# A change to a kernel

A Trainium2 kernel in Tile for eight cores. Each change is traced through the code before it is run; then its result is given, and at the end why.

## The inputs

From the reference program:

~~~python
D_MODEL = 1024
BATCH = 1
SEQ = 2048
DEPTH = 1
CTX_LEN = 256
GRID_W = 64
MIX_W = 2 * D_MODEL
SSD_W = MIX_W // 2
HY_W = MIX_W - SSD_W
SSD_HEADDIM = 64
SSD_HEADS = SSD_W // SSD_HEADDIM
SSD_GROUPS = 2
SSD_STATE = 128
SSD_CONV = 3
CHUNK = 128
HY_CONV = 3
HY_EMB = 33
HY_BANDS = (HY_EMB - 1) // 2
HY_FILT_W = 64
HY_TARGET = 1e-2
HY_FAST_PCT = 0.3
HY_SLOW_PCT = 1.5
HY_MIN_DECAY = math.log(HY_TARGET) / HY_SLOW_PCT
HY_MAX_DECAY = math.log(HY_TARGET) / HY_FAST_PCT
EPS = 1e-6
XBC_W = SSD_W + 2 * SSD_GROUPS * SSD_STATE
COL_ZS = 0
COL_XBC = COL_ZS + SSD_W
COL_DT = COL_XBC + XBC_W
COL_ZH = COL_DT + 2 * SSD_HEADS
COL_HY = COL_ZH + HY_W
IN_W = COL_HY + 3 * HY_W
kernel_name = 'hymba_ssd_hyena_prefix_dit'
~~~

The reference program's inputs, by name, type and shape, before any split over the cores:

~~~text
x: bfloat16 [1, 2048, 1024]
c: bfloat16 [1, 1024]
ctx: bfloat16 [1, 256, 1024]
c_ctx: bfloat16 [1024]
norm_w: bfloat16 [1, 1024]
ada_w: bfloat16 [1, 1024, 3072]
ada_b: bfloat16 [1, 3072]
w_in: bfloat16 [1, 1024, 6688]
ssd_conv_w: bfloat16 [1, 3, 1536]
ssd_conv_b: bfloat16 [1, 1536]
dt_bias: bfloat16 [1, 2, 16]
a_log: bfloat16 [1, 2, 16]
d_skip: bfloat16 [1, 2, 16]
hy_conv_w: bfloat16 [1, 3, 3072]
hy_conv_b: bfloat16 [1, 3072]
filt_w1: bfloat16 [1, 33, 64]
filt_b1: bfloat16 [1, 64]
filt_w2: bfloat16 [1, 64, 64]
filt_b2: bfloat16 [1, 64]
filt_w3: bfloat16 [1, 64, 64]
filt_b3: bfloat16 [1, 64]
filt_w4: bfloat16 [1, 64, 2048]
filt_freq: bfloat16 [1, 64]
hy_bias: bfloat16 [1, 1024]
gnorm_w: bfloat16 [1, 2048]
w_out: bfloat16 [1, 2048, 1024]
final_norm_w: bfloat16 [1024]
~~~

## The kernel

This version passes the check below. Parts that the changes do not touch are left out, as marked.

~~~python
import math
import numpy as np
import concourse.bass as bass
from concourse import mybir
import concourse.tile as tile
from concourse.libnrt import CoreAddress, logical_to_physical_core_id, get_dma_mask_from_physical
BF = mybir.dt.bfloat16
F32 = mybir.dt.float32
AF = mybir.ActivationFunctionType
OP = mybir.AluOpType
ALL = [list(range(8))]
EPS = 1e-6
W8 = ("core_a", "core_b", "hbm")
C_ZS, C_XBC, C_DT, C_ZH, C_HY = 0, 1024, 2560, 2592, 3616
def input_shard_spec():
    return {
        "x": (None, W8, None),
        "ctx": (None, W8, None),
        "ada_w": (None, None, W8),
        "ada_b": (None, W8),
        "dt_bias": (None, None, W8),
        "a_log": (None, None, W8),
        "d_skip": (None, None, W8),
        "hy_bias": (None, W8),
    }
def fft_consts():
# ... lines 27 to 29 left out
    kk = np.arange(32)
# ... lines 31 to 49 left out
    R = np.zeros((128, 64))
    I = np.zeros((128, 64))
# ... lines 52 to 70 left out
    G = np.zeros((2, 64, 2, 32))
    for m in range(2):
        G[m, :, m, :] = G1.reshape(64, 32)
    G = G.reshape(2, 64, 2, 8, 2, 2).transpose(0, 1, 4, 2, 3, 5)
    return (F1.reshape(128, 256), Mu.reshape(128, -1), Mi.reshape(128, -1),
            sp.reshape(128, -1), G.reshape(128, 64))
def perm_positions():
    j, m, n1 = np.meshgrid(np.arange(16), np.arange(4), np.arange(32), indexing="ij")
    return (64 * n1 + 4 * j + m).reshape(-1)
def kernel(tc, ins, outs):
    nc = tc.nc
    out = outs[0]
    V, A, P, T = nc.vector, nc.scalar, nc.gpsimd, nc.tensor
    pid = nc.partition_id()
# ... lines 85 to 88 left out
    L = 2048
# ... lines 90 to 118 left out
    with ExitStack() as es:
# ... lines 120 to 126 left out
        def sb(shape, dt, name):
            return cp.tile(shape, dt, name=name, tag=share.get(name, name))
        def wt(shape, dt, tag, bufs=2):
            return wk.tile(shape, dt, name=tag, tag=tag, bufs=bufs)
        def ps(tag, shape=(128, 512), dt=F32, bufs=None):
            if tag == "yT":
                return pp.tile(list(shape), dt, name="yT", tag="yT", bufs=2)
            return pp.tile(list(shape), dt, name=tag, tag="ps", bufs=6)
        SY, AC, PO = nc.sync, nc.scalar, nc.gpsimd
        class gated:
            def __init__(self, on):
                self.on = on
            def __enter__(self):
                state["gate"] = self.on
            def __exit__(self, *a):
                state["gate"] = None
        state = {"gate": None}
        sync_dma = SY.dma_start
        def ld(**kw):
            i = sync_dma(**kw)
            if state["gate"] is not None:
                a, b = (getattr(q, "ins", q) for q in (i, state["gate"]))
                tc.add_manual_dep(a, b.name, mybir.DependencyInfo(mybir.DependencyClass.Sync, mybir.DependencyReason.SCHED_ONLY), reason="gate")
            return i
        ada_w = sb([128, 8, 384], BF, "ada_w")
        xl = sb([128, 2, 1024], BF, "xl")
        cl = sb([32, 1024], BF, "cl")
        cvec = sb([128, 2, 8], BF, "cvec")
        adab = sb([128, 3], BF, "adab")
        nw = sb([128, 8], BF, "nw")
        fw1 = sb([33, 64], BF, "fw1")
        fw23 = sb([64, 2, 64], BF, "fw23")
        fb = sb([64, 4], BF, "fb")
        feat = sb([33, 256], F32, "feat")
        mk = sb([128, 5, 128], BF, "mk")
        ident = mk[:, 4, :]
        ngt = sb([128, 17], F32, "ngt")
        dl = sb([128, 128], F32, "dl")
        AC.dma_start(out=cvec[:, 0, :], in_=ins["c"][0].rearrange("(k p) -> p k", p=128))
        SY.dma_start(out=cvec[:, 1, :], in_=ins["c_ctx"][:].rearrange("(k p) -> p k", p=128))
        SY.dma_start(out=ada_w[:], in_=ins["ada_w"][0].rearrange("(k p) c -> p k c", p=128))
        PO.dma_start(out=cl[:], in_=ins["ctx"][0])
        AC.dma_start(out=adab[:], in_=ins["ada_b"][0].rearrange("(i p) -> p i", p=128))
        SY.dma_start(out=xl[:], in_=ins["x"][0].rearrange("(t p) d -> p t d", p=128))
        PO.dma_start(out=fw1[:], in_=ins["filt_w1"][0])
        for i, nme in enumerate(["filt_b1", "filt_b2", "filt_b3", "filt_freq"]):
            PO.dma_start(out=fb[:, i:i + 1], in_=ins[nme][0].unsqueeze(1))
        PO.dma_start(out=fw23[:, 0, :], in_=ins["filt_w2"][0])
        PO.dma_start(out=fw23[:, 1, :], in_=ins["filt_w3"][0])
        SY.dma_start(out=mk[:].rearrange("p a b -> p (a b)"), in_=d_mask[:, :])
        SY.dma_start(out=feat[:], in_=d_feat[:, bass.ds(pid * 256, 256)])
        SY.dma_start(out=ngt[:], in_=d_negt[:, :])
        SY.dma_start(out=dl[:], in_=d_delta[0:1, bass.ds(pid * 128, 128)].broadcast_to([128, 128]))
        SY.dma_start(out=nw[:], in_=ins["norm_w"][0].rearrange("(k p) -> p k", p=128))
        scw = sb([128, 3], BF, "scw")
        scb = sb([128, 1], BF, "scb")
        hcw = sb([128, 3, 3], BF, "hcw")
        hcb = sb([128, 3], BF, "hcb")
        dtb = sb([128, 2, 2], BF, "dtb")
        alg = sb([128, 2, 2], BF, "alg")
# ... lines 187 to 189 left out
        csp = sb([128, 2, 128], BF, "csp")
        fw4 = sb([64, 2, 128], BF, "fw4")
        w4r = ins["filt_w4"][0].rearrange("e (u c) -> e u c", u=2)
        w_in = ins["w_in"][0].rearrange("(k p) c -> p k c", p=128)
        skp = sb([1, 128], BF, "skp")
# ... lines 195 to 199 left out
        def ldw(name, col, eng):
            w = cp.tile([128, 8, 128], BF, name=name, tag="w", bufs=4)
            ld(out=w[:], in_=w_in[:, :, bass.ds(pid * 128 + col, 128)])
            return w
        w_dt = sb([128, 8, 2, 2], BF, "w_dt")
        w_dta = sb([128, 8, 32], BF, "w_dta")
        def f32(src, shape, name):
            o = sb(shape, F32, name)
            V.tensor_copy(o[:], src[:])
            return o
        neghalf = sb([128, 2], F32, "neghalf")
        V.memset(neghalf[:], -0.5)
        def rsqrt_mean(dst, ssum, n, np_=128):
            w = ssum.shape[-1]
            V.tensor_scalar(dst, ssum, 1.0 / n, EPS, OP.mult, OP.add)
            P.tensor_tensor(dst, dst, neghalf[0:np_, 0:w], OP.pow)
        svec = sb([128, 8, 2], BF, "svec")
        ad = sb([128, 3, 2], F32, "ad")
        adg = sb([128, 8, 6], F32, "adg")
        asc = sb([128, 8, 2], F32, "asc")
        ss = sb([128, 2], F32, "ss")
        ssc = sb([32, 1], F32, "ssc")
        junk = sb([128, 1024], BF, "junk")
        rx = sb([128, 2], F32, "rx")
        rc = sb([32, 1], F32, "rc")
        xn = sb([128, 2, 1024], BF, "xn")
        src0 = sb([128, 8, 160], BF, "src0")
        src1 = sb([128, 8, 128], BF, "src1")
        xg0 = xp.tile([128, 8, 8, 160], BF, name="xg0", offset=0)
        xg1 = xp.tile([128, 8, 8, 128], BF, name="xg1", offset=20480)
        sc1 = sb([64, 1], F32, "sc1")
        sc2 = sb([64, 3], F32, "sc2")
        MAGIC = 1.5 * 2.0 ** 23
        h3 = sb([64, 256], BF, "h3")
        h3g = sb([64, 8, 256], BF, "h3g")
        win = sb([128, 16, 128], BF, "win")
        ENG = mybir.EngineType
        with tc.manual_schedule(engines={ENG.DVE, ENG.Activation}):
            A.activation(svec[:].rearrange("p k i -> p i k"), cvec[:], AF.Silu)
            adps = ps("mm")
            for i in range(3):
                for kk in range(8):
                    T.matmul(adps[:, 2 * i:2 * i + 2], ada_w[:, kk, 128 * i:128 * i + 128], svec[:, kk, :], start=kk == 0, stop=kk == 7)
            ad_i = V.tensor_tensor(ad[:], adps[:, 0:6].rearrange("p (i j) -> p i j", i=3), adab[:].unsqueeze(2).broadcast_to([128, 3, 2]), OP.add)
            with tc.collective(replica_groups=ALL, shared_outs=[adg[:]], sems=1) as cc:
                inc = cc.remote_dma_broadcast_einops(adg[:], ad[:].rearrange("p i j -> p (i j)"), remote_sem=cc.sems[0], repeat="R p f -> S p R f")
                cc.wait_inc(cc.sems[0], inc, acquire=[adg[:]])
            adv = adg[:].rearrange("p r (i j) -> p (r i) j", i=3)
            with gated(ad_i):
                ld(out=w_bc[:], in_=w_in[:, :, C_XBC + 1024:C_XBC + 1536])
                for i in range(4):
                    ld(out=bcw[:, i, 0:3], in_=ins["ssd_conv_w"][0].rearrange("t c -> c t")[1024 + 128 * i:1152 + 128 * i, :])
                ld(out=bcw[:, :, 3], in_=ins["ssd_conv_b"][0][1024:1536].rearrange("(i c) -> c i", c=128))
                ld(out=scw[:], in_=ins["ssd_conv_w"][0].rearrange("t c -> c t")[bass.ds(pid * 128, 128), :])
                ld(out=scb[:], in_=ins["ssd_conv_b"][0].unsqueeze(1)[bass.ds(pid * 128, 128), :])
                for i in range(3):
                    ld(out=hcw[:, i, :], in_=ins["hy_conv_w"][0].rearrange("t c -> c t")[bass.ds(pid * 128 + 1024 * i, 128), :])
                ld(out=hcb[:], in_=ins["hy_conv_b"][0].rearrange("(i c) -> c i", i=3)[bass.ds(pid * 128, 128), :])
                ld(out=fw4[:], in_=w4r[:, :, bass.ds(pid * 128, 128)])
                ld(out=w_dta[:], in_=w_in[:, :, C_DT:C_DT + 32])
            A.activation(junk[0:32, :], cl[:], AF.Square, accum_out=ssc[:])
            A.activation(junk[:], xl[:, 0, :], AF.Square, accum_out=ss[:, 0:1])
            junk2 = sb([128, 1024], BF, "cn")
            V.scalar_tensor_tensor(junk2[:], xl[:, 1, :], 1.0, xl[:, 1, :], OP.mult, OP.mult, accum_out=ss[:, 1:2])
            rsqrt_mean(rc[:], ssc[:], 1024, 32)
            rsqrt_mean(rx[:], ss[:], 1024)
            fw1f = f32(fw1, [33, 64], "fw1f")
            fbf = f32(fb, [64, 4], "fbf")
            V.tensor_scalar(sc1[:], fbf[:, 3:4], 1.0 / (2 * math.pi), None, OP.mult)
            V.tensor_scalar(sc2[:], fbf[:, 0:3], sc1[:], None, OP.mult)
            fw23f = f32(fw23, [64, 2, 64], "fw23f")
            state["cur"] = feat
            def layer(l):
                zp = ps("mm", (64, 256))
                T.matmul(zp[:], fw1f[:] if l == 0 else fw23f[:, l - 1, :], state["cur"][:], start=True, stop=True)
                yv = wt([64, 256], F32, "t1")
                rv = wt([64, 256], F32, "t2")
                V.tensor_scalar(yv[:], zp[:], sc1[:], sc2[:, l:l + 1], OP.mult, OP.add)
                V.tensor_scalar(rv[:], yv[:], MAGIC, MAGIC, OP.add, OP.subtract)
                V.tensor_tensor(yv[:], yv[:], rv[:], OP.subtract)
                hn = h3 if l == 2 else wt([64, 256], F32, "E")
                A.activation(hn[:], yv[:], AF.Sin, scale=6.283185)
                state["cur"] = hn
            for i in range(2):
                V.tensor_scalar(xn[:, i, :], xl[:, i, :], rx[:, i:i + 1], None, OP.mult)
            cn = sb([32, 1024], BF, "cnn")
            V.tensor_scalar(cn[:], cl[:], rc[:], None, OP.mult)
            layer(0)
            tpc = ps("tp", (128, 8, 32), BF)
            tps = []
            for t2 in range(2):
                tps.append([ps("tp", (128, 4, 128), BF) for _ in range(2)])
                for kk in range(8):
                    T.transpose(tps[t2][kk // 4][:, kk % 4, :], xn[:, t2, 128 * kk:128 * kk + 128], ident)
                if t2 == 0:
                    for kk in range(8):
                        T.transpose(tpc[:, kk, :], cn[:, 128 * kk:128 * kk + 128], mk[0:32, 4, 0:32])
            V.scalar_tensor_tensor(asc[:], adv[:, 8:16, :], 1.0, nw[:].unsqueeze(2).broadcast_to([128, 8, 2]), OP.add, OP.mult)
            def modulate(dst, src, kk, eng):
                if eng is V:
                    return V.tensor_scalar(dst, src, asc[:, kk, 0:1], adv[:, kk, 0:1], OP.mult, OP.add)
                return A.activation(dst, src, AF.Identity, scale=asc[:, kk, 0:1], bias=adv[:, kk, 0:1])
            ctm = wt([128, 8, 32], F32, "t1")
            for q in range(4):
                modulate(src0[:, q, 32:160], tps[0][0][:, q, :], q, V)
                modulate(src0[:, 4 + q, 32:160], tps[0][1][:, q, :], 4 + q, A)
            V.tensor_tensor(ctm[:], tpc[:], asc[:, :, 1:2].broadcast_to([128, 8, 32]), OP.mult)
            last_src0 = V.tensor_tensor(src0[:, :, 0:32], ctm[:], adv[:, 0:8, 1:2].broadcast_to([128, 8, 32]), OP.add)
            with gated(last_src0):
                w_xs = ldw("w_xs", C_XBC, SY)
            layer(1)
            for q in range(4):
                last_src = modulate(src1[:, q, :], tps[1][0][:, q, :], q, V)
                modulate(src1[:, 4 + q, :], tps[1][1][:, q, :], 4 + q, A)
            layer(2)
        with tc.collective(replica_groups=ALL, shared_outs=[xg0[:], xg1[:], h3g[:]], sems=3) as cc:
            inc = cc.remote_dma_broadcast_einops(xg0[:].rearrange("p r k t -> p r (k t)"), src0[:].rearrange("p k t -> p (k t)"), remote_sem=cc.sems[0], repeat="R p f -> S p R f")
            inc1 = cc.remote_dma_broadcast_einops(xg1[:].rearrange("p r k t -> p r (k t)"), src1[:].rearrange("p k t -> p (k t)"), remote_sem=cc.sems[1], repeat="R p f -> S p R f")
            inc2 = cc.remote_dma_broadcast_einops(h3g[:], h3[:], remote_sem=cc.sems[2], repeat="R p f -> S p R f")
            cc.wait_inc(cc.sems[0], inc, acquire=[xg0[:]])
            cc.wait_inc(cc.sems[1], inc1, acquire=[xg1[:]])
            cc.wait_inc(cc.sems[2], inc2, acquire=[h3g[:]])
        with gated(last_src):
            ld(out=skp[:], in_=ins["hy_bias"][0:1, :])
            ld(out=dtb[:], in_=ins["dt_bias"][:].broadcast_to([128, 2, 2]))
            ld(out=alg[:], in_=ins["a_log"][:].broadcast_to([128, 2, 2]))
            ld(out=cF1[:], in_=d_F1[:, :])
            ld(out=csp[:].rearrange("p a b -> p (a b)"), in_=d_sp[:, :])
            for d in range(2):
                ld(out=w_dt[:, :, d, :], in_=w_in[:, :, bass.ds(pid * 2 + C_DT + 16 * d, 2)])
            for h in range(2):
                ld(out=dsk[64 * h:64 * h + 64, :], in_=ins["d_skip"][:, :, h].broadcast_to([64, 2]))
            ld(out=gw[:], in_=ins["gnorm_w"][0].rearrange("(i c) -> c i", i=2)[bass.ds(pid * 128, 128), :])
        h3v = h3g[:].rearrange("p r (a b) -> p (r a) b", a=2)
        bc_in32 = sb([128, 8, 300], F32, "bc_in")
        bc_in = bc_in32[:].bitcast(BF)
        bc32 = sb([128, 8, 300], F32, "bc")
        bc = bc32[:].bitcast(BF)
        xcg = sb([128, 8, 256], BF, "xcg")
        ones = sb([128, 128], BF, "ones")
        V.memset(ones[:], 1.0)
        fw4sd = sb([64, 2, 128], BF, "fw4sd")
        dgc = sb([128, 4, 3, 128], BF, "dgc")
        with tc.issue_after(last_src.ins):
            bcwf = f32(bcw, [128, 4, 4], "bcwf")
            hcwf = f32(hcw, [128, 3, 3], "hcwf")
            hcbf = f32(hcb, [128, 3], "hcbf")
            scwf = f32(scw, [128, 3], "scwf")
            scbf = f32(scb, [128, 1], "scbf")
            V.tensor_tensor(fw4sd[:, 0, :], fw4[:, 0, :], fw4[:, 1, :], OP.add)
            V.tensor_tensor(fw4sd[:, 1, :], fw4[:, 0, :], fw4[:, 1, :], OP.subtract)
            for q in range(4):
                for t3 in range(3):
                    V.tensor_scalar(dgc[:, q, t3, :], ident, scwf[:, t3:t3 + 1] if q == 0 else hcwf[:, q - 1, t3:t3 + 1], None, OP.mult)
        def flat(ap):
            return ap.rearrange("p a b -> p (a b)")
        hold = {}
        def g_bc():
            cvs = []
            cvb = sb([128, 4, 4, 64], F32, "cvb")
            def fin(i):
                A.activation(bc_in[:, 4 * (i % 2), 256 * (i // 2):256 * (i // 2) + 256], flat(cvs[i]), AF.Silu)
            for i in range(4):
                g, isc = i % 2, i // 2
                o = ps("mm", (128, 288))
                for kk in range(8):
                    T.matmul(o[:, 0:160], w_bc[:, kk, 128 * i:128 * i + 128], src0[:, kk, :], start=kk == 0, stop=kk == 7)
                for kk in range(8):
                    T.matmul(o[:, 160:288], w_bc[:, kk, 128 * i:128 * i + 128], src1[:, kk, :], start=kk == 0, stop=kk == 7)
                cv = cvb[:, i]
                cvs.append(cv)
                pv = o[:, 32:288].rearrange("p (r t) -> p r t", t=64)
                A.activation(cv, pv, AF.Identity, bias=bcwf[:, i, 3:4], scale=bcwf[:, i, 1:2])
                V.scalar_tensor_tensor(cv[:, :, 1:64], pv[:, :, 0:63], bcwf[:, i, 0:1], cv[:, :, 1:64], OP.mult, OP.add)
                V.scalar_tensor_tensor(cv[:, :, 0:63], pv[:, :, 1:64], bcwf[:, i, 2:3], cv[:, :, 0:63], OP.mult, OP.add)
                V.tensor_copy(bc_in[:, 4 * g, 512 + 32 * isc:544 + 32 * isc], o[:, 0:32])
                with tc.issue_after(last_src.ins):
                    V.tensor_copy(bc_in[:, 4 * g, 576 + 4 * isc:580 + 4 * isc], bcw[:, i, :])
                for j in range(4 * i, 4 * i + 4):
                    A.activation(win[:, j, :], dl[:], AF.Exp, scale=ngt[:, j:j + 1])
                yield
            od = ps("mm", (128, 2, 32))
            for t2 in range(2):
                for kk in range(8):
                    l = src1[:, kk, :] if t2 else src0[:, kk, 32:160]
                    T.matmul(od[:, t2, :], l, w_dta[:, kk, :], start=kk == 0, stop=kk == 7)
                V.tensor_copy(bc_in32[:, :, 292 + 4 * t2:296 + 4 * t2].rearrange("p s (d h) -> p s d h", d=2),
                              od[:, t2, :].rearrange("p (d s h) -> p s d h", d=2, h=2))
            for i in range(4):
                fin(i)
            seen = sb([1, 2], BF, "seen")
            xc_i = P.tensor_copy(seen[:], xg0[0:1, 0, 0, 0:2])
            for g in range(2):
                with tc.issue_after((xc_i if g else last_src).ins):
                    hold["last_bc"] = V.tensor_copy(bc_in[:, 4 * g + 1:4 * g + 4, 0:584], bc_in[:, 4 * g, 0:584].unsqueeze(1).broadcast_to([128, 3, 584]))
            with tc.collective(replica_groups=ALL, shared_outs=[bc32[:]], sems=1, stream="b") as cc:
                inc = cc.remote_dma_broadcast_einops(bc32[:], bc_in32[:], remote_sem=cc.sems[0], rearrange="R p S f -> S p R f")
                cc.wait_inc(cc.sems[0], inc, acquire=[bc32[:]])
            yield
        def Bc(ch):
            return bc[:, ch // 2, 128 * (ch % 2):128 * (ch % 2) + 128]
        def Cc(ch):
            return bc[:, ch // 2, 256 + 128 * (ch % 2):384 + 128 * (ch % 2)]
        HH = sb([128, 2, 32, 128], BF, "H")
        Hr, Hi = HH[:, 0], HH[:, 1]
        def g_fwd(XT, res):
            As = wt([128, 32, 2, 64], BF, "big8", bufs=2)
            Asv = As[:].rearrange("p b r (j m) -> p j (b r) m", j=16)
            for j2 in range(8):
                o = ps("mm", (128, 2, 256))
                for jj in range(2):
                    T.matmul(o[:, jj, :], XT[:, 2 * j2 + jj, :], cF1[:], start=True, stop=True)
                src = o[:].rearrange("p j (q m) -> p j q m", m=4)
                if j2 % 2:
                    A.activation(Asv[:, 2 * j2:2 * j2 + 2], src, AF.Copy)
                else:
                    V.tensor_copy(Asv[:, 2 * j2:2 * j2 + 2], src)
                if j2 % 2:
                    yield
            A2 = wt([128, 32, 128], BF, "big8", bufs=2)
            for b8 in range(4):
                o = ps("tp", (128, 8, 128), BF)
                for b in range(8):
                    T.transpose(o[:, b, :], As[:, 8 * b8 + b].rearrange("p r n -> p (r n)"), ident)
                V.tensor_copy(A2[:, 8 * b8:8 * b8 + 8, :], o[:])
                yield
            res.append(A2)
        def g_filt():
            sdf = sb([128, 2, 16, 128], BF, "sdf")
            sf, df = sdf[:, 0], sdf[:, 1]
            for j2 in range(8):
                hp = ps("mm", (128, 2, 2, 128))
                for jj in range(2):
                    T.matmul(flat(hp[:, jj]), h3v[:, 2 * j2 + jj, :], flat(fw4sd[:]), start=True, stop=True)
                V.tensor_tensor(sdf[:, :, 2 * j2:2 * j2 + 2, :].rearrange("p u j c -> p j u c"), hp[:],
                                win[:, 2 * j2:2 * j2 + 2, :].unsqueeze(2).broadcast_to([128, 2, 2, 128]), OP.mult)
                if j2 == 0:
                    h0 = ps("mm", (1, 128))
                    T.matmul(h0[:], h3v[:, 0, 0:1], fw4[:, 0, :], start=True, stop=True)
                    V.tensor_tensor(sf[0:1, 0, :], h0[:], skp[:], OP.add)
                    V.tensor_copy(df[0:1, 0, :], h0[:])
                if j2 % 2:
                    yield
            for XT, H, which in ((sf, Hr, 0), (df, Hi, 1)):
# ... lines 444 to 446 left out
                for b4 in range(8):
                    o = ps("mm", (128, 4, 128))
                    for bb in range(4):
                        b = 4 * b4 + bb
                        if b == 0:
                            T.matmul(o[:, bb, :], csp[:, which, :], A2[:, b, :], start=True, stop=True)
                            continue
                        T.matmul(o[0:64, bb, :], cMu[:, b, 64 * which:64 * which + 64], A2[:, b, :], start=True, stop=True)
                    if b4 == 0:
                        A.activation(H[:, 0, :], o[:, 0, :], AF.Copy, scale=1.0 - 2 * which)
                    lo = 0 if b4 else 1
                    if which == 0 or b4 % 2 == 0:
                        V.tensor_scalar(H[0:64, 4 * b4 + lo:4 * b4 + 4, :], o[0:64, lo:4], 1.0 - 2 * which, None, OP.mult)
                    else:
                        A.activation(H[0:64, 4 * b4:4 * b4 + 4, :], o[0:64], AF.Copy, scale=1.0 - 2 * which)
                    if b4 % 4 == 3:
                        lo = 1 if b4 == 3 else 16
                        SY.dma_start(out=H[64:128, lo:4 * b4 + 4, :], in_=H[0:64, lo:4 * b4 + 4, :])
                    if b4 % 2:
                        yield
        def proj(w, c, rh):
            o = ps("mm", (128, 512))
            for kk in range(8):
                if c == 0:
                    rhs = xg0[:, 4 * rh:4 * rh + 4, kk, 32:160]
                else:
                    rhs = xg1[:, 4 * rh:4 * rh + 4, kk, :]
                T.matmul(o[:], w[:, kk, :], rhs, start=kk == 0, stop=kk == 7)
            return o
        def tview(tl, c, rh):
            return tl[:, 1024 * c + 512 * rh:1024 * c + 512 * rh + 512]
        def g_conv(w, q, fin):
            pend = None
            def conv(c, rh, yb):
                o2 = ps("mm", (128, 8, 64))
                T.matmul(o2[:], dgc[:, q, 1, :], yb[:], start=True, stop=False, skip_group_check=True)
                T.matmul(o2[:, :, 1:64], dgc[:, q, 0, :], yb[:, :, 0:63], start=False, stop=False, skip_group_check=True)
                T.matmul(o2[:, :, 0:63], dgc[:, q, 2, :], yb[:, :, 1:64], start=False, stop=True, skip_group_check=True)
                fin(c, rh, flat(o2[:]))
            for c in range(2):
                for rh in range(2):
                    o = proj(w, c, rh)
                    yb = wt([128, 8, 64], BF, "yb", bufs=3)
                    A.activation(flat(yb[:]), o[:], AF.Copy)
                    if pend:
                        conv(*pend)
                    pend = (c, rh, yb)
                    yield
            conv(*pend)
            yield
        def g_gate(w, dst):
            for c in range(2):
                for rh in range(2):
                    o = proj(w, c, rh)
                    A.activation(tview(dst, c, rh), o[:], AF.Silu)
                    yield
        def tok(tl, ch):
            off = 1024 * (ch % 2) + 128 * (ch // 2)
            return tl[:, off:off + 128]
# ... lines 506 to 509 left out
        cpar = sb([128, 2, 4], F32, "cpar")
        dt = sb([128, 18, 4], F32, "dt")
        dn = sb([128, 18, 4], F32, "dn")
        aneg = sb([128, 4], F32, "aneg")
        abf = sb([128, 18, 4], BF, "abf")
        te = sb([128, 18, 4], F32, "te")
        ee = sb([128, 18, 4], F32, "ee")
        dec = sb([128, 18, 4], F32, "dec")
        eev = ee[:].rearrange("p c (d h) -> p c d h", d=2)
        gwf = sb([128, 2], F32, "gwf")
        dsum = sb([128, 1], F32, "dsum")
        def g_dt():
            P.tensor_copy(xcg[:].rearrange("p k (r t) -> p k r t", r=8), xg0[:, :, :, 0:32].rearrange("p r k t -> p k r t"))
            with tc.issue_after(hold["last_bc"].ins):
                V.tensor_copy(gwf[:], gw[:])
                V.tensor_tensor(dsum[:], dsk[:, 0:1], dsk[:, 1:2], OP.add)
            yield from g_conv(w_xs, 0, lambda c, rh, o: A.activation(tview(xs, c, rh), o, AF.Silu, bias=scbf[:]))
            dtp = ps("mm", (128, 2, 4))
            for m in range(2):
                for kk in range(8):
                    T.matmul(dtp[:, m, :], xcg[:, kk, 128 * m:128 * m + 128], w_dt[:, kk].rearrange("p d h -> p (d h)"), start=kk == 0, stop=kk == 7)
            bias = dtb[:].rearrange("p d h -> p (d h)")
            V.tensor_tensor(dt[:, 16:18], dtp[:], bias.unsqueeze(1).broadcast_to([128, 2, 4]), OP.add)
            V.tensor_tensor(dt[:, 0:16].rearrange("p (r t) e -> p r t e", t=2), bc32[:, :, 292:300].rearrange("p r (t e) -> p r t e", t=2),
                            bias.unsqueeze(1).unsqueeze(1).broadcast_to([128, 8, 2, 4]), OP.add)
            V.tensor_scalar(dn[:], dt[:], -1.0, None, OP.mult)
            V.tensor_tensor(dn[:], dt[:], dn[:], OP.min)
            o = ps("mm", (128, 256))
            for kk in range(8):
                T.matmul(o[:], w_xs[:, kk, :], xcg[:, kk, :], start=kk == 0, stop=kk == 7)
            V.tensor_copy(craw[:].rearrange("p i (r t) -> p i r t", r=8), bc[:, :, 512:576].rearrange("p r (i t) -> p i r t", i=2))
            V.tensor_copy(cpar[:].rearrange("p i t -> p (i t)"), bc[:, 0, 576:584])
            cvs = []
            for src, w0, w1, w2, b in ((o[:], scwf[:, 0:1], scwf[:, 1:2], scwf[:, 2:3], scbf[:]),
                                       *((craw[:, i, :], cpar[:, i, 0:1], cpar[:, i, 1:2], cpar[:, i, 2:3], cpar[:, i, 3:4]) for i in range(2))):
                cv = wt([128, 256], F32, "cvx", bufs=3)
                A.activation(cv[:], src, AF.Identity, bias=b, scale=w1)
                V.scalar_tensor_tensor(cv[:, 1:256], src[:, 0:255], w0, cv[:, 1:256], OP.mult, OP.add)
                V.scalar_tensor_tensor(cv[:, 0:255], src[:, 1:256], w2, cv[:, 0:255], OP.mult, OP.add)
                cvs.append(cv)
            yield
            for cv, dst in zip(cvs, (xsc[:], BCc[:, 0, :], BCc[:, 1, :])):
                A.activation(dst, cv[:], AF.Silu)
            A.activation(dn[:], dn[:], AF.Exp)
            A.activation(aneg[:], alg[:].rearrange("p d h -> p (d h)"), AF.Exp)
            A.activation(dn[:], dn[:], AF.Ln, bias=1.0)
            V.scalar_tensor_tensor(dt[:], dt[:], 0.0, dn[:], OP.max, OP.add)
            V.scalar_tensor_tensor(abf[:], dt[:], -1.0, aneg[:].unsqueeze(1).broadcast_to([128, 18, 4]), OP.mult, OP.mult)
            yield
            cum = ps("mm", (128, 5, 72))
            ab2 = abf[:].rearrange("p c e -> p (c e)")
            for i, m in enumerate([mk[:, 2, :], mk[:, 3, :], mk[:, 0, :], mk[:, 1, :], ones[:]]):
                T.matmul(cum[:, i, :], m, ab2, start=True, stop=True)
            cmv = cum[:].rearrange("p i (c d h) -> p i c d h", d=2, h=2)
            tev = te[:].rearrange("p c (d h) -> p c d h", d=2)
            for d in range(2):
                A.activation(tev[:, :, d, :], cmv[:, d, :, d, :], AF.Exp)
                A.activation(eev[:, :, d, :], cmv[:, 2 + d, :, d, :], AF.Exp)
            A.activation(dec[:].rearrange("p c e -> p (c e)"), cum[:, 4, :], AF.Exp)
            yield
        def g_states():
            xdt = hold["xdt"] = sb([128, 16, 2, 128], BF, "xdt")
            stt = hold["stt"] = sb([128, 18, 256], BF, "stt")
            xdc = sb([128, 2, 2, 128], BF, "xdc")
            pend = None
            def fin(c0, n, bt, xe):
                for q2 in range(0, n, 2):
                    so = ps("ss", (128, 2, 256))
                    for q in range(2):
                        T.matmul(so[:, q, :], bt[:, q2 + q, :], xe[:, q2 + q, :], start=True, stop=True)
                    A.activation(stt[:, c0 + q2:c0 + q2 + 2, :], so[:], AF.Copy)
            for grp in ([16, 17], [0, 1, 2, 3], [12, 13, 14, 15], [4, 5, 6, 7], [8, 9, 10, 11]):
                n, c0 = len(grp), grp[0]
                xt = ps("tp", (128, 4, 2, 128), BF)
                for q, ch in enumerate(grp):
                    if ch < 16:
                        xc, bcc = tok(xs, ch), Bc(ch)
                    else:
                        xc, bcc = xsc[:, 128 * (ch - 16):128 * (ch - 15)], BCc[:, 0, 128 * (ch - 16):128 * (ch - 15)]
                    T.transpose(xt[:, q, 0, :], xc, ident)
                    T.transpose(xt[:, q, 1, :], bcc, ident)
                bt = wt([128, 4, 128], BF, "bt", bufs=2)
                V.tensor_copy(bt[:, 0:n], xt[:, 0:n, 1, :])
                xd = xdc[:] if c0 == 16 else xdt[:, c0:c0 + n]
                for d in range(2):
                    V.tensor_tensor(xd[:, :, d, :].rearrange("p c (h q) -> p c h q", h=2),
                                    xt[:, 0:n, 0, :].rearrange("p c (h q) -> p c h q", h=2),
                                    dt[:, c0:c0 + n, 2 * d:2 * d + 2].unsqueeze(3).broadcast_to([128, n, 2, 64]), OP.mult)
                xe = wt([128, 4, 256], BF, "am", bufs=2)
                P.tensor_tensor(xe[:, 0:n].rearrange("p c (e q) -> p (c e) q", e=4), xd.rearrange("p c d (h q) -> p (c d h) q", h=2),
                                te[:, c0:c0 + n].rearrange("p c e -> p (c e)").unsqueeze(2).broadcast_to([128, 4 * n, 64]), OP.mult)
# ... lines 601 to 605 left out
            fin(*pend)
            hold["hpv"] = stt
            orders = [[16, 17] + list(range(16)), [17, 16] + list(range(15, -1, -1))]
            prevs = [stt[:, orders[d][0], 128 * d:128 * d + 128] for d in range(2)]
            for n in range(1, 18):
                for d in range(2):
                    ch, prev = orders[d][n], prevs[d]
                    if n < 17:
                        nxt = wt([128, 128], F32, f"st{d}", bufs=3)
                        for h in range(2):
                            hs, dc = slice(64 * h, 64 * h + 64), dec[:, ch, 2 * d + h:2 * d + h + 1]
                            V.scalar_tensor_tensor(nxt[:, hs], prev[:, hs], dc, stt[:, ch, 128 * d + 64 * h:128 * d + 64 * h + 64], OP.mult, OP.add)
                    if ch < 16:
                        P.tensor_copy(stt[:, ch, 128 * d:128 * d + 128], prev)
# ... lines 620 to 622 left out
        def g_gb():
            gb.append(sb([128, 1024], BF, "gb"))
            for hf in range(2):
                o = ps("mm")
                dg = wt([128, 4, 128], BF, "t1")
                with tc.issue_after(hold["last_bc"].ins):
                    V.tensor_tensor(dg[:], ident.unsqueeze(1).broadcast_to([128, 4, 128]), adv[:, 16 + 4 * hf:20 + 4 * hf, 0:1].broadcast_to([128, 4, 128]), OP.mult)
                T.matmul(o[:], ones[:], flat(dg[:]), start=True, stop=True)
                A.activation(gb[0][:, 512 * hf:512 * hf + 512], o[:], AF.Copy)
                yield
# ... lines 633 to 635 left out
        def fin_v(c, rh, o):
            o2 = o.rearrange("p (r a q) -> p a r q", r=4, a=2)
            for a in range(2):
                V.scalar_tensor_tensor(uw[:, c, a, 4 * rh:4 * rh + 4], o2[:, a], hcbf[:, 2:3],
                                       tview(x1, c, rh).rearrange("p (r a q) -> p a r q", r=4, a=2)[:, a], OP.add, OP.mult)
        def g_x1v():
            yield from g_conv(w_x1, 2, lambda c, rh, o: A.activation(tview(x1, c, rh), o, AF.Identity, bias=hcbf[:, 1:2]))
            yield from g_conv(w_v, 3, fin_v)
        def g_spec():
# ... lines 645 to 647 left out
                o = ps("tp", (128, 8, 128), BF)
# ... lines 649 to 655 left out
            Y = hold["Y"] = wt([128, 32, 128], BF, "big8", bufs=2)
            for b4 in range(8):
                o1 = ps("mm", (128, 4, 128))
                o2 = ps("mm", (128, 4, 128))
# ... lines 660 to 675 left out
        def exchange(i, c):
            yg, yo = yg32[i][c], yo32[i][c]
            with tc.collective(replica_groups=ALL, shared_outs=[yo[:]], sems=1, stream=f"y{i}{c}") as cc:
                inc = cc.remote_dma_broadcast_einops(yo[:], yg[:], remote_sem=cc.sems[0], rearrange="R p S f -> S p R f")
                cc.wait_inc(cc.sems[0], inc, acquire=[yo[:]])
            sst = wt([128, 1], F32, "sst")
            V.tensor_reduce(sst[:], yo[:, :, 64], axis=mybir.AxisListType.X, op=OP.add)
            rrs[i][c] = wt([128, 1], F32, f"rr{i}")
            rsqrt_mean(rrs[i][c][:], sst[:], 1024)
        def g_ssd(zs):
# ... lines 686 to 688 left out
            yo32[0] = [cp.tile([128, 8, 65], F32, name=f"yo0_{c}", tag="w", bufs=4) for c in range(2)]
# ... lines 690 to 694 left out
            def close(c4):
                sl = slice(512 * c4, 512 * c4 + 512)
                V.scalar_tensor_tensor(ys[:, sl], xs[:, sl], dsum[:], yTs[c4][:], OP.mult, OP.add)
                V.tensor_tensor(ys[:, sl], ys[:, sl], zs[:, sl], OP.mult)
                c, r4 = c4 // 2, 4 * (c4 % 2)
                A.activation(yg32[0][c][:].bitcast(BF)[:, r4:r4 + 4, 0:128], ys[:, sl].rearrange("p (r t) -> p r t", r=4), AF.Copy, scale=gwf[:, 0:1])
                A.activation(y2[:, sl], ys[:, sl], AF.Square)
            def sums(c4):
                c, r4 = c4 // 2, 4 * (c4 % 2)
                so = ps("mm", (128, 4))
                for q in range(4):
                    T.matmul(so[:, q:q + 1], y2[:, 512 * c4 + 128 * q:512 * c4 + 128 * q + 128], ones[:, 0:1], start=True, stop=True)
                V.tensor_copy(yg32[0][c][:, r4:r4 + 4, 64], so[:])
            def fin(c4, cq, ch, M, ti):
                if cq == 0:
                    yTs[c4] = ps("yT", (128, 512))
                yc = yTs[c4][:, 128 * cq:128 * cq + 128]
                for h in range(2):
                    for d in range(2):
                        T.matmul(yc[64 * h:64 * h + 64, :], xdt[:, ch, d, 64 * h:64 * h + 64], M[:, d, h, :], start=d == 0, stop=False, skip_group_check=True)
                for d in range(2):
                    T.matmul(yc, ti[:, d].rearrange("p h q -> p (h q)"), ident, start=False, stop=d == 1, skip_group_check=True)
                if cq == 3:
                    close(c4)
            for c4 in range(4):
                for cq in range(4):
# ... lines 721 to 727 left out
                    sg = ps("ss", (128, 2, 2, 128))
# ... lines 729 to 731 left out
                    gi = ps("tp", (128, 512))
                    T.matmul(gi[:, 0:128], Bc(ch), Cc(ch), start=True, stop=True)
                    T.matmul(gi[:, 128:384], Cc(ch), hpv[:, ch, :], start=True, stop=True)
                    E = wt([128, 2, 2, 128], BF, "E")
# ... lines 736 to 741 left out
                    M = wt([128, 2, 2, 128], BF, "M", bufs=3)
# ... lines 743 to 759 left out
        def g_x0(zh):
            x0 = hold["x0"] = sb([128, 2048], BF, "x0")
            yield from g_conv(w_x0, 1, lambda c, rh, o: V.scalar_tensor_tensor(tview(x0, c, rh), o, hcbf[:, 0:1], tview(zh, c, rh), OP.add, OP.mult))
        def g_inv():
# ... lines 764 to 766 left out
                o = ps("mm", (128, 4, 2, 64))
# ... lines 768 to 779 left out
                o = ps("tp", (128, 8, 128), BF)
# ... lines 781 to 791 left out
            yo32[1] = [cp.tile([128, 8, 65], F32, name=f"yo1_{c}", tag="w", bufs=4) for c in range(2)]
            def last(c, m16):
                o = ps("mm", (128, 32, 16))
                for m in range(16):
                    T.matmul(flat(o[:, 2 * m:2 * m + 2, :]), Bt[:, 16 * m16 + m, :], cG[:, 32 * c:32 * c + 32], start=True, stop=True)
                dv = yh[:, 1024 * c:1024 * c + 1024].rearrange("p (q n) -> p q n", n=64)[:, :, 32 * m16:32 * m16 + 32]
                xv = x0[:, 1024 * c:1024 * c + 1024].rearrange("p (q n) -> p q n", n=64)[:, :, 32 * m16:32 * m16 + 32]
                V.tensor_tensor(dv, o[:].rearrange("p n q -> p q n"), xv, OP.mult)
            def gate(c):
                sl = slice(1024 * c, 1024 * c + 1024)
                A.activation(y2[:, sl], yh[:, sl], AF.Square)
                V.tensor_scalar(yg32[1][c][:].bitcast(BF)[:, :, 0:128], yh[:, sl].rearrange("p (r t) -> p r t", r=8), gwf[:, 1:2], None, OP.mult)
            def send(c):
                so = ps("mm", (128, 8))
                for b in range(8):
                    T.matmul(so[:, b:b + 1], y2[:, 1024 * c + 128 * b:1024 * c + 128 * b + 128], ones[:, 0:1], start=True, stop=True)
                V.tensor_copy(yg32[1][c][:, :, 64], so[:])
                exchange(1, c)
# ... lines 810 to 824 left out
        def g_oproj(i, tt, wo, o1):
            for hf in range(2):
                o = ps("mm")
                yv = yo32[i][tt][:].bitcast(BF)
                for R in range(8):
                    T.matmul(o[:], yv[:, R, 0:128], wo[:, 8 * i + R, 512 * hf:512 * hf + 512], start=R == 0, stop=R == 7)
                sl = slice(512 * hf, 512 * hf + 512)
                tg = wt([128, 512], F32, "am")
                V.scalar_tensor_tensor(tg[:], o[:], rrs[i][tt][:], gb[0][:, sl], OP.mult, OP.mult)
                (P if (i, tt) == (0, 1) else V).tensor_tensor(o1[:, sl], tg[:], xl[:, tt, sl] if i == 0 else o1[:, sl], OP.add)
                yield
        def drive(*gens):
            live = list(gens)
            while live:
                for it in list(live):
                    g, n = it
                    for _ in range(n):
                        try:
                            next(g)
                        except StopIteration:
                            live.remove(it)
                            break
        def take(g, n):
            for _ in range(n):
                if next(g, "end") == "end":
                    return
        with tc.manual_schedule(engines={ENG.PE, ENG.Activation}):
# ... lines 852 to 894 left out
            wo = xp.tile([128, 16, 1024], BF, name="wo", offset=0)
            def g_x0inv():
                wor = ins["w_out"][0].rearrange("(k p) c -> p k c", p=128)
                for i in range(4):
                    SY.dma_start(out=wo[:, 4 * i:4 * i + 4, :], in_=wor[:, 4 * i:4 * i + 4, :])
                yield from g_inv()
# ... lines 901 to 904 left out
            o1t = [xp.tile([128, 1024], F32, name="o1_0", offset=32768)]
# ... lines 906 to 925 left out
        for tt in range(2):
# ... lines 927 to 931 left out
                fj = sb([128, 1024], BF, "junk")
# ... lines 933 to 945 left out
            with tc.collective(replica_groups=ALL, shared_outs=[gath[tt]], sems=2, stream=f"o{tt}") as cc:
                for arm in tc.SwitchCoreId([mybir.EngineType.Pool], n=128):
# ... lines 948 to 950 left out
                    R = arm.logical % 8
# ... lines 952 to 956 left out
                    else:
                        cc.wait_entry_barrier(synchronizes=[gath[tt]])
                        tot = 0
                        for q in range(1, 8):
                            fr_ = logical_to_physical_core_id(l0 + q, arm.node_id_4)
                            tot += bin(get_dma_mask_from_physical(fr_, to)).count("1")
                        for hf in range(2):
                            cc.wait_inc(cc.sems[hf], tot, acquire=[gath[tt][:, 4 * hf:4 * hf + 4]])
            with tc.If(pid == 0):
                SY.dma_start(out=orv[tt, :, 0], in_=ofs[tt][:])
# ... lines 967 to 970 left out
~~~

## The check

Each version is built for the chip and then run in the instruction-level simulator with its race detector on. The run must end, and the outputs must be finite and agree with the reference within bounds. A version can fail by a data race, a semaphore race, a deadlock, NaN or inf, wrong values, a read of memory that it has not written, or a refusal by the build. The simulator fills memory that was never written with NaN and refuses most reads of bytes that still belong to an earlier tile. Tile gives a tile its slot at its first write; tiles of one tag take their slots in the order in which the code first writes them, while other ready work may be reordered; a deadlock over slots is found when the kernel is built.

## Change 1, to the kernel above

~~~diff
--- before.py
+++ after.py
@@ -236,6 +236,7 @@
         ENG = mybir.EngineType
         with tc.manual_schedule(engines={ENG.DVE, ENG.Activation}):
             A.activation(svec[:].rearrange("p k i -> p i k"), cvec[:], AF.Silu)
+            A.activation(junk[:, 0:2], neghalf[:], AF.Exp)
             adps = ps("mm")
             for i in range(3):
                 for kk in range(8):
@@ -255,36 +256,20 @@
                 for i in range(3):
                     ld(out=hcw[:, i, :], in_=ins["hy_conv_w"][0].rearrange("t c -> c t")[bass.ds(pid * 128 + 1024 * i, 128), :])
                 ld(out=hcb[:], in_=ins["hy_conv_b"][0].rearrange("(i c) -> c i", i=3)[bass.ds(pid * 128, 128), :])
-                ld(out=fw4[:], in_=w4r[:, :, bass.ds(pid * 128, 128)])
                 ld(out=w_dta[:], in_=w_in[:, :, C_DT:C_DT + 32])
-            A.activation(junk[0:32, :], cl[:], AF.Square, accum_out=ssc[:])
             A.activation(junk[:], xl[:, 0, :], AF.Square, accum_out=ss[:, 0:1])
             junk2 = sb([128, 1024], BF, "cn")
             V.scalar_tensor_tensor(junk2[:], xl[:, 1, :], 1.0, xl[:, 1, :], OP.mult, OP.mult, accum_out=ss[:, 1:2])
+            A.activation(junk[0:32, :], cl[:], AF.Square, accum_out=ssc[:])
+            def window(a, b):
+                for j in range(a, b):
+                    A.activation(win[:, j, :], dl[:], AF.Exp, scale=ngt[:, j:j + 1])
+            window(0, 4)
+            rsqrt_mean(rx[:], ss[:], 1024)
             rsqrt_mean(rc[:], ssc[:], 1024, 32)
-            rsqrt_mean(rx[:], ss[:], 1024)
-            fw1f = f32(fw1, [33, 64], "fw1f")
-            fbf = f32(fb, [64, 4], "fbf")
-            V.tensor_scalar(sc1[:], fbf[:, 3:4], 1.0 / (2 * math.pi), None, OP.mult)
-            V.tensor_scalar(sc2[:], fbf[:, 0:3], sc1[:], None, OP.mult)
-            fw23f = f32(fw23, [64, 2, 64], "fw23f")
-            state["cur"] = feat
-            def layer(l):
-                zp = ps("mm", (64, 256))
-                T.matmul(zp[:], fw1f[:] if l == 0 else fw23f[:, l - 1, :], state["cur"][:], start=True, stop=True)
-                yv = wt([64, 256], F32, "t1")
-                rv = wt([64, 256], F32, "t2")
-                V.tensor_scalar(yv[:], zp[:], sc1[:], sc2[:, l:l + 1], OP.mult, OP.add)
-                V.tensor_scalar(rv[:], yv[:], MAGIC, MAGIC, OP.add, OP.subtract)
-                V.tensor_tensor(yv[:], yv[:], rv[:], OP.subtract)
-                hn = h3 if l == 2 else wt([64, 256], F32, "E")
-                A.activation(hn[:], yv[:], AF.Sin, scale=6.283185)
-                state["cur"] = hn
-            for i in range(2):
-                V.tensor_scalar(xn[:, i, :], xl[:, i, :], rx[:, i:i + 1], None, OP.mult)
+            V.tensor_scalar(xn[:, 0, :], xl[:, 0, :], rx[:, 0:1], None, OP.mult)
             cn = sb([32, 1024], BF, "cnn")
             V.tensor_scalar(cn[:], cl[:], rc[:], None, OP.mult)
-            layer(0)
             tpc = ps("tp", (128, 8, 32), BF)
             tps = []
             for t2 in range(2):
@@ -307,18 +292,35 @@
             last_src0 = V.tensor_tensor(src0[:, :, 0:32], ctm[:], adv[:, 0:8, 1:2].broadcast_to([128, 8, 32]), OP.add)
             with gated(last_src0):
                 w_xs = ldw("w_xs", C_XBC, SY)
-            layer(1)
+                ld(out=fw4[:], in_=w4r[:, :, bass.ds(pid * 128, 128)])
+            window(4, 10)
+            V.tensor_scalar(xn[:, 1, :], xl[:, 1, :], rx[:, 1:2], None, OP.mult)
+            fw1f = f32(fw1, [33, 64], "fw1f")
+            fbf = f32(fb, [64, 4], "fbf")
+            V.tensor_scalar(sc1[:], fbf[:, 3:4], 1.0 / (2 * math.pi), None, OP.mult)
+            V.tensor_scalar(sc2[:], fbf[:, 0:3], sc1[:], None, OP.mult)
+            fw23f = f32(fw23, [64, 2, 64], "fw23f")
+            state["cur"] = feat
             for q in range(4):
                 last_src = modulate(src1[:, q, :], tps[1][0][:, q, :], q, V)
                 modulate(src1[:, 4 + q, :], tps[1][1][:, q, :], 4 + q, A)
-            layer(2)
-        with tc.collective(replica_groups=ALL, shared_outs=[xg0[:], xg1[:], h3g[:]], sems=3) as cc:
+            window(10, 12)
+            def layer(l):
+                zp = ps("mm", (64, 256))
+                T.matmul(zp[:], fw1f[:] if l == 0 else fw23f[:, l - 1, :], (state["cur"])[:], start=True, stop=True)
+                yv = wt([64, 256], F32, "t1")
+                rv = wt([64, 256], F32, "t2")
+                V.tensor_scalar(yv[:], zp[:], sc1[:], sc2[:, l:l + 1], OP.mult, OP.add)
+                V.tensor_scalar(rv[:], yv[:], MAGIC, MAGIC, OP.add, OP.subtract)
+                V.tensor_tensor(yv[:], yv[:], rv[:], OP.subtract)
+                hn = h3 if l == 2 else wt([64, 256], F32, "E")
+                A.activation(hn[:], yv[:], AF.Sin, scale=6.283185)
+                state["cur"] = hn
+        with tc.collective(replica_groups=ALL, shared_outs=[xg0[:], xg1[:]], sems=2) as cc:
             inc = cc.remote_dma_broadcast_einops(xg0[:].rearrange("p r k t -> p r (k t)"), src0[:].rearrange("p k t -> p (k t)"), remote_sem=cc.sems[0], repeat="R p f -> S p R f")
             inc1 = cc.remote_dma_broadcast_einops(xg1[:].rearrange("p r k t -> p r (k t)"), src1[:].rearrange("p k t -> p (k t)"), remote_sem=cc.sems[1], repeat="R p f -> S p R f")
-            inc2 = cc.remote_dma_broadcast_einops(h3g[:], h3[:], remote_sem=cc.sems[2], repeat="R p f -> S p R f")
             cc.wait_inc(cc.sems[0], inc, acquire=[xg0[:]])
             cc.wait_inc(cc.sems[1], inc1, acquire=[xg1[:]])
-            cc.wait_inc(cc.sems[2], inc2, acquire=[h3g[:]])
         with gated(last_src):
             ld(out=skp[:], in_=ins["hy_bias"][0:1, :])
             ld(out=dtb[:], in_=ins["dt_bias"][:].broadcast_to([128, 2, 2]))
@@ -342,15 +344,10 @@
         dgc = sb([128, 4, 3, 128], BF, "dgc")
         with tc.issue_after(last_src.ins):
             bcwf = f32(bcw, [128, 4, 4], "bcwf")
-            hcwf = f32(hcw, [128, 3, 3], "hcwf")
-            hcbf = f32(hcb, [128, 3], "hcbf")
-            scwf = f32(scw, [128, 3], "scwf")
-            scbf = f32(scb, [128, 1], "scbf")
-            V.tensor_tensor(fw4sd[:, 0, :], fw4[:, 0, :], fw4[:, 1, :], OP.add)
-            V.tensor_tensor(fw4sd[:, 1, :], fw4[:, 0, :], fw4[:, 1, :], OP.subtract)
-            for q in range(4):
-                for t3 in range(3):
-                    V.tensor_scalar(dgc[:, q, t3, :], ident, scwf[:, t3:t3 + 1] if q == 0 else hcwf[:, q - 1, t3:t3 + 1], None, OP.mult)
+        hcwf = sb([128, 3, 3], F32, "hcwf")
+        hcbf = sb([128, 3], F32, "hcbf")
+        scwf = sb([128, 3], F32, "scwf")
+        scbf = sb([128, 1], F32, "scbf")
         def flat(ap):
             return ap.rearrange("p a b -> p (a b)")
         hold = {}
@@ -371,13 +368,23 @@
                 pv = o[:, 32:288].rearrange("p (r t) -> p r t", t=64)
                 A.activation(cv, pv, AF.Identity, bias=bcwf[:, i, 3:4], scale=bcwf[:, i, 1:2])
                 V.scalar_tensor_tensor(cv[:, :, 1:64], pv[:, :, 0:63], bcwf[:, i, 0:1], cv[:, :, 1:64], OP.mult, OP.add)
-                V.scalar_tensor_tensor(cv[:, :, 0:63], pv[:, :, 1:64], bcwf[:, i, 2:3], cv[:, :, 0:63], OP.mult, OP.add)
+                hold["cv"] = V.scalar_tensor_tensor(cv[:, :, 0:63], pv[:, :, 1:64], bcwf[:, i, 2:3], cv[:, :, 0:63], OP.mult, OP.add)
                 V.tensor_copy(bc_in[:, 4 * g, 512 + 32 * isc:544 + 32 * isc], o[:, 0:32])
                 with tc.issue_after(last_src.ins):
                     V.tensor_copy(bc_in[:, 4 * g, 576 + 4 * isc:580 + 4 * isc], bcw[:, i, :])
-                for j in range(4 * i, 4 * i + 4):
-                    A.activation(win[:, j, :], dl[:], AF.Exp, scale=ngt[:, j:j + 1])
+                if i < 2:
+                    window(12 + 2 * i, 14 + 2 * i)
+                if i in (1, 2):
+                    layer(i - 1)
                 yield
+            with tc.issue_after(hold["cv"].ins):
+                V.tensor_copy(hcwf[:], hcw[:])
+                V.tensor_copy(hcbf[:], hcb[:])
+                V.tensor_copy(scwf[:], scw[:])
+                V.tensor_copy(scbf[:], scb[:])
+                for q in range(4):
+                    for t3 in range(3):
+                        V.tensor_scalar(dgc[:, q, t3, :], ident, scwf[:, t3:t3 + 1] if q == 0 else hcwf[:, q - 1, t3:t3 + 1], None, OP.mult)
             od = ps("mm", (128, 2, 32))
             for t2 in range(2):
                 for kk in range(8):
@@ -387,6 +394,10 @@
                               od[:, t2, :].rearrange("p (d s h) -> p s d h", d=2, h=2))
             for i in range(4):
                 fin(i)
+            layer(2)
+            with tc.collective(replica_groups=ALL, shared_outs=[h3g[:]], sems=1, stream="f") as cc:
+                inc2 = cc.remote_dma_broadcast_einops(h3g[:], h3[:], remote_sem=cc.sems[0], repeat="R p f -> S p R f")
+                cc.wait_inc(cc.sems[0], inc2, acquire=[h3g[:]])
             seen = sb([1, 2], BF, "seen")
             xc_i = P.tensor_copy(seen[:], xg0[0:1, 0, 0, 0:2])
             for g in range(2):
@@ -522,6 +533,8 @@
             P.tensor_copy(xcg[:].rearrange("p k (r t) -> p k r t", r=8), xg0[:, :, :, 0:32].rearrange("p r k t -> p k r t"))
             with tc.issue_after(hold["last_bc"].ins):
                 V.tensor_copy(gwf[:], gw[:])
+                V.tensor_tensor(fw4sd[:, 0, :], fw4[:, 0, :], fw4[:, 1, :], OP.add)
+                V.tensor_tensor(fw4sd[:, 1, :], fw4[:, 0, :], fw4[:, 1, :], OP.subtract)
                 V.tensor_tensor(dsum[:], dsk[:, 0:1], dsk[:, 1:2], OP.add)
             yield from g_conv(w_xs, 0, lambda c, rh, o: A.activation(tview(xs, c, rh), o, AF.Silu, bias=scbf[:]))
             dtp = ps("mm", (128, 2, 4))
~~~

### Trace

1. The hunks, in order.
 - Hunk 1: an ACT `Exp` into `junk[:, 0:2]` from `neghalf`.
 - Hunk 2: the `fw4` load leaves the `ad_i` gate; the two ACT squares swap; `window` is added and `window(0, 4)` called; `rx` now precedes `rc`; the filter constants and `layer(0)` go; only `xn[:, 0]` and `cn` remain here.
 - Hunk 3: `fw4` is loaded under `last_src0`; `window(4, 10)`, `xn[:, 1]`, the constants, `window(10, 12)` and the `layer` definition arrive; the `xg0`/`xg1` collective loses `h3g`, with `sems` 3→2.
 - Hunk 4: `hcwf, hcbf, scwf, scbf` become bare tiles; the `fw4sd` and `dgc` writes leave.
 - Hunk 5: `g_bc` keeps `hold["cv"]`, calls `window(12 + 2 * i, ...)` and `layer(i - 1)`, then fills the four tiles and `dgc`.
 - Hunk 6: `layer(2)` and an `h3g` collective on stream "f".
 - Hunk 7: the `fw4sd` writes go into `g_dt`.

2. Is the added `Exp` legal and initialised? `neghalf` is [128, 2] F32, filled by `V.memset(neghalf[:], -0.5)` earlier. The output `junk[:, 0:2]` is [128, 2] BF in SBUF. The next ACT instruction touching `junk` is `A.activation(junk[:], xl[:, 0, :], AF.Square, ...)`, a WAW pair that Tile records from the two accesses. The third writer is the `cl` square on partitions 0–31. None of these values is read; `ss[:, 0:1]` and `ssc` have distinct accumulator destinations.

3. Does moving the reductions starve a reader? ACT order is Silu, Exp, Square xl, Square cl, four window Exps. `rsqrt_mean(rx...)` needs `ss[:, 0:1]` from ACT and `ss[:, 1:2]` from DVE, both issued before it. `rc` needs `ssc`, issued before `window`. Both pows run on Pool over SBUF operands. No step of this chain waits on a later DVE or ACT instruction.

4. Can the manual DVE and ACT orders cycle with the transposes? DVE order is `xn[:, 0]`, `cn`, `asc`, src0 modulates, `ctm`, `last_src0`, `xn[:, 1]`, constants, src1 modulates. Transposes for t2 = 0 read `xn[:, 0]` and `cn`. Those for t2 = 1 read `xn[:, 1]`, which is issued before the src1 modulates on DVE. ACT runs the src0 modulates, `window(4, 10)`, the src1 modulates. PSUM tag "ps" has six slots: `adps`, `tps[0]` twice, `tpc`, `tps[1]` twice make six. So `tps[1]` being late blocks nothing before it, and the former `zp` tiles no longer compete here.

5. Is every `win` column written once? The ranges are 0–3, 4–9, 10–11, then i = 0: 12–13, i = 1: 14–15. For i = 2 and 3 `if i < 2` is false. Sixteen columns are covered. Each reads `dl` and `ngt[:, j:j + 1]`, loaded on SY at the start and gated by nothing. The result is complete by the second trip of `g_bc`, earlier than before.

6. Do `layer` and its names exist when called? `layer` closes over `fw1f`, `fw23f`, `sc1`, `sc2`, `feat`, all traced before `g_bc` is driven. `state["cur"] = feat` is set before; `gated` alters only `state["gate"]`. Calls are i = 1: layer 0, i = 2: layer 1, after the loop: layer 2. `zp` rows are 64, and the contractions are 33 for layer 0 and 64 for the others, as the shapes of `fw1f` and `fw23f` require. Layer 2 writes `h3`, BF [64, 256]. The arithmetic is unchanged.

7. Can the second block's manual PE and ACT orders deadlock on layers? PE: o0, o1, zp0, o2, zp1, o3, `od`, zp2. ACT: Identity 0, win, Identity 1, win, Sin0, Identity 2, Sin1, Identity 3, four Silus, Sin2. zp1 waits Sin0, which waits DVE work on zp0, earlier on PE. Sin1 waits zp1; Identity 3 waits o3, after zp1 on PE. zp2 waits Sin1, ahead of Sin2. Each edge points backwards.

 Slots: "ps" has six, and the eighth write, zp2, needs a free slot, such as that of the second tile, o1. That tile is read by the Identity, two DVE taps and `V.tensor_copy(... o[:, 0:32])`, none of which needs zp2. Tag "t1" has two slots: `ctm`, yv0, yv1, yv2. yv1 follows the read of `ctm`, and yv2 follows Sin0. "t2" and "E" are the same kind of chain, with hn0 and hn1 filling "E" and the 1024-byte `E` of `g_ssd` coming later.

8. Do the moved constants precede their readers? `hcwf`, `hcbf`, `scwf`, `scbf` and `dgc` are written after the fourth yield of `g_bc`, before its final yield. Readers are `g_conv` (`dgc`), `g_dt` (`scbf`, `scwf`), `fin_v`, `g_x1v` and `g_x0`. `g_dt` reads `hold["last_bc"]` at its first step, set at the end of `g_bc`, so `g_dt` is traced after all those writes. `g_x1v` and `g_x0` carry no such key, and the driving lines 852–894 are left out. `issue_after(hold["cv"].ins)` names the last tap of i = 3, earlier on DVE, and adds only a backward same-engine edge. The sources `hcw`, `hcb`, `scw`, `scb` are loaded under `ad_i`.

9. Is `h3g` written before it is read? `h3v` is only a view, built as before. The writer is now the "f" collective at the end of `g_bc`; readers are the `h3v` matmuls of `g_filt`. Tracing `g_filt` before the end of `g_bc` would read unwritten bytes. In the former code `win` columns were all written only by the fourth trip of `g_bc`, so a full `g_filt` already had to finish after most of it, though this does not settle its start. The order is on left-out lines.

10. Does the new collective mix semaphores or hang? Its `cc.sems[0]` is its own with `sems=1`; the `xg0`/`xg1` collective now uses indices 0 and 1 of two. Stream "f" is a name used by no printed collective. If its wait holds Pool, `seen` and "b" are later; a peer's `h3` depends on Sin2, hence on `src0`/`src1`, constants and PE, and not on "b". No cross-core cycle appears. `h3` is BF [64, 256] into `h3g` [64, 8, 256] with the former pattern.

11. Does `fw4sd` precede `g_filt`? The writes are in `g_dt`'s first step, before its first yield, ordered on DVE after `last_bc`. `fw4` is loaded under `last_src0`, far ahead; Tile tracks the DMA write against both DVE reads and the `h0` matmul. `g_filt` reads `flat(fw4sd[:])` at j2 = 0, so its start must follow one step of `g_dt`. That order is also left out. In step 8's terms, `g_dt` is held behind `g_bc`, so if `g_filt` starts after `g_dt` the concern of step 9 closes with it.

12. Could shared tags alter slots? `share` is among left-out lines 120–126; tile sizes are unchanged, so no space grows. Lifetimes of `feat`, `fw1f` and `fw23f` stretch into `g_bc`, and a shared slot among them cannot be judged from print.

13. Weighing: no printed line gives a fault. Arithmetic, column coverage, queue orders and slot chains close. The riskiest new access is the `fw4sd` read in `g_filt`, closed only if `g_dt`'s first step precedes it; an early reader would meet unwritten memory. Next is `h3g`, written by the "f" collective, with `cc.wait_inc(cc.sems[0], inc2, acquire=[h3g[:]])` ordering readers traced later. The forecast is a pass, with a read of unwritten data as the chief alternative.

Verdict before the run: it passes the check (chance of passing: 73 in 100).

### Result

The version produced NaN or inf.

~~~text
concourse.bass_interp.WorkerFailure: Worker process crashed during simulation: 1 (exit code 1), 2 (exit code 1), 4 (exit code 1), 5 (exit code 1), 6 (exit code 1), 7 (exit code 1), 8 (exit code 1)
Worker 1 raised bass_rust.NonfiniteError: tp_264 has 16384 nan elements, 100%
(The other workers' errors are in this exception's `raised`, and on stderr.)
~~~

## Trying a fix

The message names a `tp` tile whose 16384 elements, 128 by 128, are all NaN. One `T.transpose` into `tps[t2][kk // 4][:, kk % 4, :]` writes exactly that many. The loop over `t2` still traces both rounds right after `cn`, and round 1 reads `xn[:, 1, ...]`. The change moved its only writer, `V.tensor_scalar(xn[:, 1, :], ...)`, behind `window(4, 10)`. Dependencies follow code order, so the eight transposes of round 1 do not wait for the later write, and they read memory that still holds NaN. Step 4 compared that write only with the src1 modulates, not with the transposes that feed them. A repair has to trace the transposes of half 1 after the write. Moving them keeps the late scaling that the change wants; hoisting the write would undo it.

~~~diff
--- before.py
+++ after.py
@@ -273,5 +273,5 @@
             tpc = ps("tp", (128, 8, 32), BF)
             tps = []
-            for t2 in range(2):
+            def turn(t2):
                 tps.append([ps("tp", (128, 4, 128), BF) for _ in range(2)])
                 for kk in range(8):
@@ -280,4 +280,5 @@
                     for kk in range(8):
                         T.transpose(tpc[:, kk, :], cn[:, 128 * kk:128 * kk + 128], mk[0:32, 4, 0:32])
+            turn(0)
             V.scalar_tensor_tensor(asc[:], adv[:, 8:16, :], 1.0, nw[:].unsqueeze(2).broadcast_to([128, 8, 2]), OP.add, OP.mult)
             def modulate(dst, src, kk, eng):
@@ -296,4 +297,5 @@
             window(4, 10)
             V.tensor_scalar(xn[:, 1, :], xl[:, 1, :], rx[:, 1:2], None, OP.mult)
+            turn(1)
             fw1f = f32(fw1, [33, 64], "fw1f")
             fbf = f32(fb, [64, 4], "fbf")
~~~

`turn(1)` follows the write of `xn[:, 1]` and precedes the src1 modulates, so each reader has its writer earlier in the code. The first writes of the six PSUM tiles keep their order, and DVE reaches the scaling before anything that needs these transposes. What remains is what the first fault may have hidden: `fw4sd` and `h3g` against the start of `g_filt`, and longer lives of `feat` and `fw1f` under a shared tag, all resting on left-out lines. A pass is more likely than not. Chance of passing: 80 in 100.

The patched version passed the check.

The run confirms that `turn(1)` behind the `xn[:, 1]` write cures the fault, and that the order around `fw4sd`, `h3g` and the longer-lived tiles passes too; the patched version was not run on a chip. It adds no more order than the data needs, gives up no part of the change, and no other printed place needs mending. The phrase "a `tp` tile whose 16384 elements" in the text before the patch is wrong: each `tps` tile holds 65536, and one transpose writes 16384.

## Why change 1 failed

The deciding rule is Tile's tracking: a read depends only on writes that the code has already traced, so a write traced later becomes a write after that read and supplies it with nothing. In the passing kernel, `for i in range(2):` wrote both halves of `xn` before the loop of transposes, which is what protected the unchanged loop.

The result on a chip would be wrong too. Nothing makes the transposes wait for the normalised rows, so `src1` would be built from whatever those bytes held. This was not run there.

The trace in hindsight. Step 4 went wrong. It said "Those for t2 = 1 read `xn[:, 1]`, which is issued before the src1 modulates on DVE." It took for granted that the transposes would wait for that write. In the diff, the loop's first line is unchanged context at the end of hunk 2, while the added `xn[:, 1]` line stands in hunk 3 below it, so the printed order already showed the read first. Step 1 had even listed "only `xn[:, 0]` and `cn` remain here". Step 13's "no printed line gives a fault" was therefore false, and a read of unwritten data, its chief alternative, came true on `xn` rather than on `fw4sd` or `h3g`.

Step 10 allowed that the "f" wait might hold Pool. By default `cc.wait_inc` executes nothing and holds no engine; this core's later accesses to `h3g` wait.

The alternatives kept open in steps 9, 11 and 13, early reads of `h3g` and `fw4sd`, were not the cause. The patched version leaves those lines as they were and passes, so they did not fail its check. The same holds for the shared slots that step 12 could not judge.

To carry over. When a change moves a write of a tile, or of a part of it, later in the code, find every reader of those bytes in program order, including unchanged loops between the old and new places. Tile orders a read only after writes already traced.
